# A change to a kernel

A Trainium2 kernel in raw Bass. Each change is traced through the code before it is run; then its result is given, and at the end why.

## The inputs

From the reference program:

~~~python
D_MODEL = 1024
BATCH = 1
SEQ = 256
DEPTH = 2
GRID_W = 64
CTX_LEN = 256
N_MIXERS = 3
N_MOD = 9
NORM_EPS = 1e-6
D_FF = 2816
FFT_GROUPS = 8
FFT_GROUP_W = D_MODEL // FFT_GROUPS
RET_HEADS = D_MODEL // 256
RET_DK = D_MODEL // RET_HEADS
RET_DV = 2 * RET_DK
RET_HK = RET_HEADS * RET_DK
RET_HV = RET_HEADS * RET_DV
RET_CHUNK = 128
ROPE_BASE = 10000.0
ROPE_FREQS = RET_DK // 4
S5_GROUP = 16
S5_GROUPS = D_MODEL // S5_GROUP
S5_STATE = 64
S5_DT_MIN = 0.001
S5_DT_MAX = 0.1
S5_C_STD = 0.5
N_FNET = (DEPTH + 2) // N_MIXERS
N_RET = (DEPTH + 1) // N_MIXERS
N_S5 = DEPTH // N_MIXERS
D_MIX = D_MODEL
SSD_INNER = D_MIX // 2
SSD_HEAD_DIM = 64
SSD_HEADS = SSD_INNER // SSD_HEAD_DIM
SSD_GROUPS = 2
SSD_STATE = 128
SSD_CONV = 4
SSD_CHUNK = 128
SSD_XBC = SSD_INNER + 2 * SSD_GROUPS * SSD_STATE
POOL_WIDTH = D_MIX // 4
POOL_GROUPS = 4
POOL_GROUP_DIM = POOL_WIDTH // POOL_GROUPS
ATTN_WIDTH = D_MIX - SSD_INNER - POOL_WIDTH
ATTN_HEAD_DIM = 64
ROPE_THETA = 500000.0
def setup_inputs(seed=0):
    out = dict(first_inputs(seed))
    for name, value in second_inputs(seed + 1).items():
        if name != "x":
            out[name + "_2"] = value
    return out
def setup_inputs(seed=0):
    import zlib
    import numpy as np
    out = dict(_drawn_inputs(seed))
    spreads = {}
    factors = {'norm_g': 3.113, 'conv_b_2': 4.713, 'd_skip_2': 2.803}
    for name, (base, spread) in spreads.items():
        noise = np.random.default_rng([zlib.crc32(name.encode()), seed]).standard_normal(out[name].shape)
        drawn = base * np.exp(spread * noise) if base else spread * noise
        out[name] = jnp.asarray(drawn.astype(out[name].dtype))
    for name, factor in factors.items():
        out[name] = (out[name] * factor).astype(out[name].dtype)
    return out
~~~

## The kernel

This version passes the check below. Parts that the changes do not touch are left out, as marked.

~~~python
import math
import numpy as np
import concourse.bass as bass
from concourse import mybir
from contextlib import ExitStack
P = 128
D = 1024
DT = D // P
SEQ = 256
NTOK = 2 * SEQ
DFF = 2816
FT = DFF // P
# ... lines 13 to 16 left out
RET_HEADS, RET_DK, RET_DV = 4, 256, 512
# ... lines 18 to 26 left out
def offsets(fields):
    at, out = 0, {}
# ... lines 29 to 73 left out
class Tally:
# ... lines 75 to 78 left out
    def add(self, stage):
# ... lines 80 to 98 left out
def host_tables():
# ... lines 100 to 109 left out
    grid_w, freqs = 64, RET_DK // 4
    inv = np.exp(-math.log(10000.0) * np.arange(freqs) / freqs)
    pos = np.stack([n // grid_w, n % grid_w])
    ang = inv[np.arange(P) % freqs][:, None, None] * pos[None]
# ... lines 114 to 119 left out
    swap = np.zeros((P, P), f)
    swap[np.arange(P) ^ freqs, np.arange(P)] = 1.0
    ret[:, 1536:1664] = swap
# ... lines 123 to 142 left out
TWO_FIELDS = [("tri", 512), ("band", 2048), ("cos", 256), ("sin", 256), ("mask", 512), ("swap", 128),
              ("ident", 128)]
TWO_AT, TWO_N = offsets(TWO_FIELDS)
def build(nc, T):
    f32, f32r = mybir.dt.float32, mybir.dt.float32r
    ALU, ACT = mybir.AluOpType, mybir.ActivationFunctionType
    AX = mybir.AxisListType.X
# ... lines 150 to 156 left out
    def stats(tokens, source, half=False, of="h"):
        c = {"stat": 1} if source == "gemm" else {"stat": 1, "sq": 4, "sum": 2}
        return Stage("stats", c, tokens=tokens, source=source, half=half)
# ... lines 160 to 163 left out
    def block1():
# ... lines 165 to 169 left out
        for i in range(2):
            for piece in range(3):
# ... lines 172 to 174 left out
                out.append(Stage("apply", {"xr": DT, "uhi": DT, "ulo": DT}, tokens=tokens, mod=True, piece=piece))
                if piece != 1:
                    j = piece // 2
                    ahead = {(0, 0): [(0, 1), (0, 2)], (0, 2): [(1, 0)], (1, 0): [(1, 1), (1, 2)], (1, 2): []}[i, piece]
                    w, at = T["ffn_w_in"][i, j], 0
# ... lines 180 to 183 left out
                    for n, src, after, brings in parts:
                        out.append(Gemm("up", n, [4, 4], two_halves(w, DFF, at), tokens, evac="swiglu",
                                        k_outer=at == 0, waits="ulo" if at == 0 else None, wide=True, first=at,
# ... lines 187 to 189 left out
                        at += n
# ... lines 191 to 199 left out
                else:
# ... lines 201 to 205 left out
                    out.append(Stage("retention", {"mix_lo": RET_HEADS}))
# ... lines 207 to 209 left out
        out.append(Stage("final", {"post": DT}))
        return out
    def block2(l):
# ... lines 213 to 215 left out
        def ffn(n, pre, post):
            gate, up = w(f"ff{n}_w_gate_2"), w(f"ff{n}_w_up_2")
            pick = lambda it, pair, k0, kt: rows((gate, up)[pair])[:, k0:k0 + kt, bass.ds(it * UCOLS, UCOLS)]
            return [Stage("gain", {"uhi": DT, "ulo": DT, "sq": 4, "sum": 2}, gain=pre),
# ... lines 220 to 223 left out
                    stats(SEQ, "gemm", half=True, of="f"), Stage("post", {"post": DT, "px": DT}, gain=post)]
        return ffn(1, "pre1", "post1") + [
            stats(SEQ, "post"), Stage("apply", {"xr": DT, "uhi": DT, "ulo": DT}, tokens=SEQ, gain="mix_pre"),
# ... lines 227 to 232 left out
            stats(SEQ, "gemm", of="f"), Stage("post", {"post": DT, "px": DT}, gain="mix_post")
# ... lines 234 to 237 left out
    with ctx:
# ... lines 239 to 243 left out
        def sem(name):
            return ctx.enter_context(nc.semaphore(name))
        h = sb("h", [P, DT, NTOK])
        f_out = h[:, :, SEQ:NTOK]
        u_hi, u_lo = sb("u_hi", [P, DT, NTOK], f32r), sb("u_lo", [P, DT, NTOK], f32r)
# ... lines 249 to 252 left out
        acc = sb("acc", [P, 2, NTOK])
        rstd = sb("rstd", [P, NTOK])
        tmp1, tmp2 = sb("tmp1", [P, 2, NTOK]), sb("tmp2", [P, 2, NTOK])
# ... lines 256 to 258 left out
        coef = sb("coef", [P, 3, DT, 2])
        cond_cols = sb("cond_cols", [P, 5 * DT * 4], f32r)
        cond_hi = cond_cols[:, :].rearrange("p (g k s x) -> p g k s x", g=5, s=2, x=2)
        root_of_eps = sb("root_of_eps", [P, 1])
        turned = sb("turned", [P, 2, 2, 32])
        cond = sb("cond", [P, DT, 2])
        eps = sb("eps", [P, 2])
        g_hi, g_lo = overlay([("g_hi", [P, FT, NTOK], f32r), ("g_lo", [P, FT, NTOK], f32r)])
        dft, dft_hi, dft_lo, ab_hi, ab_lo = overlay([
            ("dft", [P, 5, SEQ], f32), ("dft_hi", [P, 5, SEQ], f32r), ("dft_lo", [P, 5, SEQ], f32r),
            ("ab_hi", [P, 2, NTOK], f32r), ("ab_lo", [P, 2, NTOK], f32r)])
        rq, rk, rv, rg, rtab, decay, weighted, lgam = overlay([
# ... lines 271 to 277 stand in the diff
        rdelta = rtab[:, 1024:1536].rearrange("p (b n) -> p b n", b=2)
        rswap = rtab[:, 1536:1664]
        tab_spec = [("tables", [P, TWO_N], f32), ("poolw", [P, 2, P], f32), ("dtw", [P, 64], f32)]
        tables, poolw, dtw, g2_hi, g2_lo = overlay(tab_spec + [
            ("g2_hi", [P, FT, SEQ], f32r), ("g2_lo", [P, FT, SEQ], f32r)])
        (_, _, _, zs, xpad, cx, pool_u, att_v, qk, xtok, cb, seg, mixf, probs, probs_t, dtw_hi, dtw_lo,
         small) = overlay([(n + "_", s, d) for n, s, d in tab_spec] + [
             ("zs", [P, 4, SEQ], f32), ("xpad", [P, 8, SEQ + 3], f32), ("cx", [P, 8, SEQ], f32),
             ("pool_u", [P, 2, SEQ], f32), ("att_v", [P, 2, SEQ], f32), ("qk", [P, 4, SEQ], f32),
             ("xtok", [P, 2, SSD_INNER], f32), ("cb", [P, 4, SEQ], f32), ("seg", [P, 2, 2, SEQ], f32),
             ("mixf", [P, 8, SEQ], f32), ("probs", [P, 2, SEQ], f32), ("probs_t", [P, 2, SEQ], f32),
# ... lines 289 to 293 left out
        small_fields, _ = offsets([(n, 16) for n in """dt_in neg_abs e_dt s_den s_dt s2 series log1p dt da neg_a
                                                       acs mx neg_mx sums inv""".split()])
        def sm(name):
            return small[:, small_fields[name]:small_fields[name] + 16].rearrange("p (b n) -> p b n", b=2)
        ps = ctx.enter_context(nc.psum_tensor("ps", [P, 8, 512], f32))
        STAT = 4
# ... lines 300 to 338 left out
        post_scaled_ready = sem("post_scaled_ready")
        dft_hi_ready = sem("dft_hi_ready")
        dft_lo_ready = sem("dft_lo_ready")
        ab_ready = sem("ab_ready")
        ab_hi_ready = sem("ab_hi_ready")
        ab_lo_ready = sem("ab_lo_ready")
        f_ready = sem("f_ready")
        f_hi_ready = sem("f_hi_ready")
        f_lo_ready = sem("f_lo_ready")
        dve_order = sem("dve_order")
# ... lines 349 to 354 stand in the diff
        decay_exp_ready = sem("decay_exp_ready")
        decays_ready = sem("decays_ready")
        head_out_copied = sem("head_out_copied")
        head_squares_ready = sem("head_squares_ready")
        head_root_ready = sem("head_root_ready")
        decay_abs_ready = sem("decay_abs_ready")
        log_gamma_ready = sem("log_gamma_ready")
        roped = sem("roped")
        exponents_ready = sem("exponents_ready")
        weighted_ready = sem("weighted_ready")
        head_sums_ready = sem("head_sums_ready")
        centred_ready = sem("centred_ready")
        gated_ready = sem("gated_ready")
# ... lines 368 to 410 left out
        def begun(value):
            return not isinstance(value, int) or value > 0
        class Order:
# ... lines 414 to 421 left out
            def link(self, ins):
                self.n = self.n + 1
                self.k = self.k + 1 if hasattr(self, "k") else 0
                ins.then_inc(self.sem, 1)
                self.eng.wait_ge(self.sem, self.n)
        def operand(g, k):
            if g.more.get("view") == "ret":
                v = [t[:, :, :].rearrange("p a (b n) -> p (a b) n", n=SEQ) for t in (u_hi, u_lo)]
                return [x[:, k, 0:g.tokens] for x in v]
            pair = (u_hi, u_lo) if g.act == "u" else (g_hi, g_lo) if g.more["wide"] else (g2_hi, g2_lo)
# ... lines 432 to 444 left out
        def split_hi(act, g, t, it, u):
# ... lines 446 to 451 left out
            act.activation(w_hi[:, slot, 0:cols], raw[:, slot, 0:cols], ACT.Copy).then_inc(hi_ready, 1)
        def split_lo(dve, g, t, it, u):
# ... lines 454 to 456 left out
            dve.tensor_tensor(w_lo[:, slot, 0:cols], raw[:, slot, 0:cols], w_hi[:, slot, 0:cols].bitcast(f32),
                              ALU.subtract).then_inc(lo_ready, 1)
# ... lines 459 to 480 left out
        def dve_turn_rows(dve, g, t, it, r):
# ... lines 482 to 485 left out
            for q in range(4):
                part = slice(32 * q, 32 * q + 32)
                rows4 = ps[part, 4 + r % 2, 0:UCOLS].rearrange("p (j n) -> p j n", j=2)
                ins = dve.transpose(turned[part, r % 2, :, :], rows4[:, :, 32 * q:32 * q + 32])
# ... lines 490 to 492 left out
            four = turned[:, r % 2, :, 0:4].rearrange("p j (s x) -> p j s x", x=2)
            dve.tensor_tensor(mod[:, piece, bass.ds((it * g.riders + r) * 2 + j0, 2), :], four[:, :, :, 0],
                              four[:, :, :, 1], ALU.add).then_inc(parts_added, 1)
# ... lines 496 to 500 left out
        def act_evacuate(act, g, t, it, pair):
            done = read[pair]
            tile2 = bass.ds(it * 4 + 2 * pair, 2)
            if g.evac == "swiglu":
                if pair == 0:
                    if g.norm_after:
                        act.wait_ge(a_normed, it + t["normed"] + 1)
                        act.activation(tmp1[:, :, 0:g.tokens], tmp1[:, :, 0:g.tokens], ACT.Silu).then_inc(done, 1)
                    else:
# ... lines 510 to 512 left out
                        act.activation(tmp1[:, :, 0:g.tokens], blocks(g, 0), ACT.Silu).then_inc(done, 1)
                else:
                    act.wait_ge(banks23_read, it + t["pair"] + 1)
                    hi = g_hi if g.more["wide"] else g2_hi
                    act.activation(hi[:, bass.ds((it + g.first) * 2, 2), 0:g.tokens], tmp2[:, :, 0:g.tokens],
                                   ACT.Copy).then_inc(g_hi_ready, 1)
                return
            if g.squares:
                act.wait_ge(done, it + t["pair"] + 1)
                act_square(act, f_out if g.evac == "store" else h, g.tokens, 2 * it + pair, t)
                return
            complete(act, g, t, it, pair)
            func = ACT.Silu if g.evac in ("to_gate", "to_z") else ACT.Copy
            if g.evac == "to_v":
                src = ps[:, 2 * pair:2 * pair + 2, :].rearrange("p b (c n) -> p (b c) n", c=2)
                dst = rv[:, :, bass.ds(it * 2 * UCOLS + pair * UCOLS, UCOLS)]
# ... lines 529 to 535 left out
            else:
                to = {"to_q": rq, "to_k": rk, "to_gate": rg, "to_z": zs}[g.evac]
                src, dst = blocks(g, pair), to[:, tile2, 0:g.tokens]
            act.activation(dst, src, func).then_inc(done, 1)
        def dve_evacuate(dve, g, t, it, pair):
            done = read[pair]
            if g.evac == "swiglu":
                per_token = rstd[:, 0:g.tokens].unsqueeze(1).to_broadcast([P, 2, g.tokens])
                if pair == 0 and g.norm_after:
# ... lines 545 to 549 left out
                    dve.tensor_tensor(tmp1[:, :, 0:g.tokens], blocks(g, 0), per_token, ALU.mult
# ... lines 551 to 572 left out
            if g.evac == "store":
                complete(dve, g, t, it, pair)
                dve.tensor_copy(f_out[:, bass.ds(it * 4 + 2 * pair, 2), :], blocks(g, pair)).then_inc(done, 1)
# ... lines 576 to 635 left out
        def arrived(pe, g, t, k):
            what = g.more.get("waits")
            if what == "ulo":
                if begun(t["ulo"] - DT + k + 1):
                    pe.wait_ge(u_lo_ready, t["ulo"] - DT + k + 1)
# ... lines 641 to 645 left out
            elif what == "mix_lo" and k == 0:
                if begun(t["mix_lo"]):
                    pe.wait_ge(mix_lo_ready, t["mix_lo"])
        def act_square(act, source, n, m, t):
# ... lines 650 to 652 left out
            out = acc if first_pair else tmp1
            act.activation(out[:, :, 0:n], source[:, 2 * m:2 * m + 2, 0:n], ACT.Square
                           ).then_inc(squares_ready, 1)
        def dve_add_squares(dve, n, m, t):
# ... lines 657 to 659 left out
            dve.tensor_tensor(acc[:, :, 0:n], acc[:, :, 0:n], tmp1[:, :, 0:n], ALU.add).then_inc(sums_ready, 1)
        def act_load_root(act):
            act.activation(root_of_eps[:, :], eps[:, 0:1], ACT.Sqrt)
        def act_stats(act, g, t):
            src, n = g.more["source"], g.more["tokens"]
            for m in range(4 if src == "post" else 0):
                act.wait_ge(post_ready, t["post"] - DT + 2 * m + 2)
                act_square(act, h, n, m, t)
            act.wait_ge(stat_ready, t["stat"] + 1)
            four = 4.0 if g.more.get("half") else 1.0
            act.activation(rstd[:, 0:n], ps[:, STAT, 0:n], ACT.Sqrt, scale=four / D,
                           bias=eps[:, 1:2] if four == 4.0 else eps[:, 0:1]).then_inc(root_ready, 1)
        def dve_stats(dve, g, t):
# ... lines 673 to 677 left out
            dve.reciprocal(rstd[:, 0:n], rstd[:, 0:n]).then_inc(rstd_ready, 1)
        def pe_stats(pe, g, t):
# ... lines 680 to 684 left out
            for i in range(2):
                pe.matmul(ps[:, STAT, 0:n], ones[:, :], acc[:, i, 0:n], start=i == 0, stop=False)
            pe.wait_ge(squares_ready, squares)
            for i in range(2):
                ins = pe.matmul(ps[:, STAT, 0:n], ones[:, :], tmp1[:, i, 0:n], start=False, stop=i == 1)
            ins.then_inc(stat_ready, 1)
        def act_apply(act, g, t):
# ... lines 692 to 695 left out
            for k in range(DT):
# ... lines 697 to 699 left out
                for out in (tmp1[:, k % 2, :], u_hi[:, k, :]):
                    if g.more.get("mod"):
                        for s in range(n // SEQ):
                            tok = slice(s * SEQ, (s + 1) * SEQ)
                            ins = act.activation(out[:, tok], tmp2[:, k % 2, tok], ACT.Identity,
                                                 scale=coef[:, g.more["piece"], k, s:s + 1],
                                                 bias=mod[:, g.more["piece"], k, s:s + 1])
                    else:
                        ins = act.activation(out[:, 0:n], tmp2[:, k % 2, 0:n], ACT.Copy,
                                             scale=lv(g.more["gain"], k))
                ins.then_inc(u_hi_ready, 1)
        def act_gain(act, g, t):
            for k in range(DT):
                if begun(t["post"] - DT + k + 1):
                    act.wait_ge(post_ready, t["post"] - DT + k + 1)
                act.activation(u_hi[:, k, 0:SEQ], h[:, k, 0:SEQ], ACT.Copy, scale=lv(g.more["gain"], k)
# ... lines 716 to 718 left out
        def dve_gain(dve, g, t):
            for k in range(DT):
                dve.wait_ge(u_hi_ready, t["uhi"] + k + 1)
                dve.scalar_tensor_tensor(u_lo[:, k, 0:SEQ], h[:, k, 0:SEQ], lv(g.more["gain"], k),
                                         u_hi[:, k, 0:SEQ].bitcast(f32), ALU.mult, ALU.subtract
# ... lines 724 to 726 left out
        def dve_apply(dve, g, t):
# ... lines 728 to 730 left out
            def scaled(k):
                if begun(t["uhi"] + k - 1):
                    dve.wait_ge(u_hi_ready, t["uhi"] + k - 1)
                dve.tensor_tensor(tmp2[:, k % 2, 0:n], h[:, k, 0:n], rstd[:, 0:n], ALU.mult
                                  ).then_inc(scaled_ready, 1)
            scaled(0)
            for k in range(DT):
                if k + 1 < DT:
                    scaled(k + 1)
                dve.wait_ge(u_hi_ready, t["uhi"] + k + 1)
                dve.tensor_tensor(u_lo[:, k, 0:n], tmp1[:, k % 2, 0:n], u_hi[:, k, 0:n].bitcast(f32),
                                  ALU.subtract).then_inc(u_lo_ready, 1)
        def dve_post(dve, g, t, first=False):
            if begun(t["stat"]):
                dve.wait_ge(rstd_ready, t["stat"])
            for k in range(DT + 1):
                if k < DT:
                    if begun(t["post"] + k - 1):
                        dve.wait_ge(post_ready, t["post"] + k - 1)
                    dve.tensor_tensor(tmp2[:, k % 2, 0:SEQ], f_out[:, k, :], rstd[:, 0:SEQ], ALU.mult
                                      ).then_inc(post_scaled_ready, 1)
                if k > 0:
                    if begun(t["px"] + k):
                        dve.wait_ge(post_scaled_ready, t["px"] + k)
                    dve.scalar_tensor_tensor(h[:, k - 1, 0:SEQ], tmp2[:, (k - 1) % 2, 0:SEQ],
                                             lv(g.more["gain"], k - 1), h[:, k - 1, 0:SEQ], ALU.mult, ALU.add
                                             ).then_inc(post_ready, 1)
        def dve_coef(dve, g, t, order):
# ... lines 759 to 762 left out
            bias = vecs("b_mod", i * 72 + piece * 24 + j0, j1 - j0).unsqueeze(2).to_broadcast([P, j1 - j0, 2])
            order.link(dve.tensor_tensor(m[:, j0:j1, :], m[:, j0:j1, :], bias, ALU.add))
            if j1 == 24 and piece != 1:
                ins = dve.tensor_scalar(m[:, 16:24, :], m[:, 16:24, :], 0.5, None, ALU.mult)
            if j0 == 0:
                gain = vecs("norm_g", (i * 3 + piece) * 8, 8).unsqueeze(2).to_broadcast([P, DT, 2])
                ins = dve.scalar_tensor_tensor(c, m[:, 8:16, :], 1.0, gain, ALU.add, ALU.mult)
            ins.then_inc(coef_ready, 1)
        def log1p(dve, order, e, den, s, s2, r, out):
            order.link(dve.tensor_scalar(den, e, 2.0, None, ALU.add))
            order.link(dve.reciprocal(den, den))
            order.link(dve.tensor_tensor(s, e, den, ALU.mult))
            order.link(dve.tensor_tensor(s2, s, s, ALU.mult))
            order.link(dve.tensor_scalar(r, s2, LOG1P_TERMS[0], None, ALU.mult))
            for c in LOG1P_TERMS[1:]:
                order.link(dve.scalar_tensor_tensor(r, r, c, s2, ALU.add, ALU.mult))
            order.link(dve.scalar_tensor_tensor(out, r, 1.0, s, ALU.add, ALU.mult))
            order.link(dve.tensor_scalar(out, out, 2.0, None, ALU.mult))
        def pe_fourier(pe, t):
            def step1(j):
# ... lines 783 to 788 left out
                for tb in range(2):
                    tok = slice(s * SEQ + tb * P, s * SEQ + (tb + 1) * P)
                    for n, (a, w) in enumerate(((u_hi, dft_hi), (u_hi, dft_lo), (u_lo, dft_hi))):
# ... lines 792 to 794 left out
            def step2(j):
# ... lines 796 to 799 left out
                for tb in range(2):
                    for part in range(2):
                        cols = slice(tb * SEQ + part * P, tb * SEQ + (part + 1) * P)
                        for a, w in ((ab_hi, dft_hi), (ab_hi, dft_lo), (ab_lo, dft_hi)):
                            ins = pe.matmul(ps[:, j % 2, 0:SEQ], a[:, j % 2, cols], w[:, 1 + 2 * part + tb, :],
# ... lines 805 to 812 left out
        def act_fourier(act, t):
            act.wait_ge(dft_landed, 16)
            act.activation(dft_hi[:, :, :], dft[:, :, :], ACT.Copy).then_inc(dft_hi_ready, 1)
            def take_ab(j):
# ... lines 817 to 819 left out
                act.activation(ab_hi[:, j % 2, :], ps[:, 5 + j % 2, :], ACT.Copy).then_inc(ab_hi_ready, 1)
            take_ab(0)
            for j in range(16):
                if j + 1 < 16:
                    take_ab(j + 1)
                g, tok = j // 2, slice((j % 2) * SEQ, (j % 2 + 1) * SEQ)
                act.wait_ge(f_ready, j + 1)
                act.activation(u_hi[:, g, tok], ps[:, j % 2, 0:SEQ], ACT.Copy).then_inc(f_hi_ready, 1)
        def dve_fourier(dve, t):
            dve.wait_ge(dft_hi_ready, 1)
            dve.tensor_tensor(dft_lo[:, :, :], dft[:, :, :], dft_hi[:, :, :].bitcast(f32), ALU.subtract
                              ).then_inc(dft_lo_ready, 1)
            def take_ab(j):
                dve.wait_ge(ab_hi_ready, j + 1)
                dve.tensor_tensor(ab_lo[:, j % 2, :], ps[:, 5 + j % 2, :], ab_hi[:, j % 2, :].bitcast(f32),
                                  ALU.subtract).then_inc(ab_lo_ready, 1)
            take_ab(0)
            for j in range(16):
                if j + 1 < 16:
                    take_ab(j + 1)
                g, tok = j // 2, slice((j % 2) * SEQ, (j % 2 + 1) * SEQ)
                dve.wait_ge(f_hi_ready, j + 1)
                dve.tensor_tensor(u_lo[:, g, tok], ps[:, j % 2, 0:SEQ], u_hi[:, g, tok].bitcast(f32),
# ... lines 843 to 865 stand in the diff
                    for i in range(2):
                        ins = pe.matmul(ps[:, 5 + kb // 2, (kb % 2) * SEQ:(kb % 2 + 1) * SEQ],
# ... lines 868 to 918 stand in the diff
            dve.wait_ge(decay_exp_ready, 1)
            log1p(dve, order, LG["e"], LG["den"], LG["s"], LG["s2"], LG["r"], LG["log1p"])
            order.link(dve.scalar_tensor_tensor(LG["lg"], x, 0.0, LG["log1p"], ALU.min, ALU.subtract))
# ... lines 922 to 968 stand in the diff
        def pe_mixer(pe, t, l):
            if begun(t["pair"]):
                pe.wait_ge(banks01_read, t["pair"])
            if begun(t["pair"]):
                pe.wait_ge(banks23_read, t["pair"])
            pe.wait_ge(tables_landed, 16)
            pe.wait_ge(dtw_lo_ready, l + 1)
            for tb in range(2):
                for k in range(DT):
                    tok = slice(tb * P, (tb + 1) * P)
                    for n, (a, w) in enumerate(((u_hi, dtw_hi), (u_hi, dtw_lo), (u_lo, dtw_hi))):
                        ins = pe.matmul(ps[:, 5, tb * 8:tb * 8 + 8], a[:, k, tok], w[:, k * 8:k * 8 + 8],
                                        start=k == 0 and n == 0, stop=k == DT - 1 and n == 2)
            ins.then_inc(dt_ready, 1)
            for i in range(4):
                ins = pe.matmul(ps[:, 6 + i // 2, (i % 2) * SEQ:(i % 2 + 1) * SEQ], tab["swap"], qk[:, i, :],
# ... lines 985 to 1017 left out
            def ssd_sums(hd):
# ... lines 1019 to 1023 left out
                for sbk in range(2):
                    ins = pe.matmul(ps[:, 6 + hd % 2, 0:SEQ], sm("da")[:, sbk, hd:hd + 1].to_broadcast([P, P]),
# ... lines 1026 to 1036 left out
            def att_scores(a):
                r = slice((a % 2) * ATTN_DH, (a % 2 + 1) * ATTN_DH)
# ... lines 1039 to 1047 left out
            def att_out(a):
# ... lines 1049 to 1051 left out
                for nb in range(2):
                    for mb in range(2):
                        at = mb * SEQ + nb * P
                        ins = pe.matmul(ps[:, 4, at:at + P], probs[:, nb, mb * P:(mb + 1) * P], tab["ident"],
# ... lines 1056 to 1071 left out
            pe.matmul(ps[:, 6, 0:SEQ], ones[:, :], acc[:, 0, 0:SEQ], start=True, stop=True
                      ).then_inc(ssd_stat_ready, 1)
        def act_mixer(act, t, l):
            act.wait_ge(dtw_landed, 16 * (l + 1))
            act.activation(dtw_hi[:, :], dtw[:, :], ACT.Copy).then_inc(dtw_hi_ready, 1)
            for j in range(8):
                act.wait_ge(conv_sum_ready, 8 * l + j + 1)
                ins = act.activation(cx[:, j, :], cx[:, j, :], ACT.Silu, bias=lv("conv_b", j))
            ins.then_inc(conv_ready, 1)
            act.wait_ge(pool_mean_ready, l + 1)
            act.activation(mixf[:, 6:8, :], ps[:, 0, :].rearrange("p (b n) -> p b n", b=2), ACT.Copy
                           ).then_inc(pool_mean_copied, 1)
            act.wait_ge(dt_taken, l + 1)
            act.activation(sm("e_dt"), sm("neg_abs"), ACT.Exp)
            act.activation(sm("neg_a")[:, 0, :], lv("a_log", 0, 8), ACT.Exp).then_inc(dt_exp_ready, 1)
            act.wait_ge(xtok_ready, l + 1)
            act.activation(xtok[:, :, :], ps[:, 4:6, :], ACT.Copy).then_inc(xtok_copied, 1)
            act.wait_ge(pool_out_taken, l + 1)
            act.activation(u_hi[:, 4:6, 0:SEQ], mixf[:, 4:6, :], ACT.Copy).then_inc(mix_hi_ready, 1)
            for x in range(4):
                for hd in (2 * x, 2 * x + 1):
                    act.wait_ge(segment_taken, l * SSD_HEADS + hd + 1)
                    act.activation(seg[:, hd % 2, :, :], seg[:, hd % 2, :, :], ACT.Exp
                                   ).then_inc(segment_exp_ready, 1)
                act.wait_ge(max_ready, l * ATTN_HEADS + x + 1)
                for nb in range(2):
                    ins = act.activation(probs[:, nb, :], probs[:, nb, :], ACT.Exp, bias=sm("neg_mx")[:, 0, nb:nb + 1],
# ... lines 1099 to 1101 left out
                act.activation(probs_t[:, :, :], ps[:, 4, :].rearrange("p (b n) -> p b n", b=2), ACT.Copy
                               ).then_inc(probs_t_copied, 1)
            act.wait_ge(att_out_ready, (l + 1) * ATTN_HEADS)
            act.activation(mixf[:, 6:8, :], ps[:, 5, :].rearrange("p (b n) -> p b n", b=2), ACT.Copy
                           ).then_inc(att_copied, 1)
            act.activation(u_hi[:, 6:8, 0:SEQ], ps[:, 5, :].rearrange("p (b n) -> p b n", b=2), ACT.Copy
                           ).then_inc(mix_hi_ready, 1)
            squares = xtok[:, :, :].rearrange("p a (b n) -> p (a b) n", b=2)
            act.wait_ge(y_gated, l + 1)
            act.activation(squares, mixf[:, 0:4, :], ACT.Square).then_inc(ssd_squares_ready, 1)
            act.wait_ge(ssd_stat_ready, l + 1)
            act.activation(rstd[:, 0:SEQ], ps[:, 6, 0:SEQ], ACT.Sqrt, scale=1.0 / SSD_INNER, bias=eps[:, 0:1]
                           ).then_inc(ssd_root_ready, 1)
            act.wait_ge(y_normed, l + 1)
            act.activation(u_hi[:, 0:4, 0:SEQ], mixf[:, 0:4, :], ACT.Copy).then_inc(mix_hi_ready, 1)
        def dve_mixer(dve, t, l, order):
            dve.wait_ge(dtw_hi_ready, l + 1)
            dve.tensor_tensor(dtw_lo[:, :], dtw[:, :], dtw_hi[:, :].bitcast(f32), ALU.subtract
# ... lines 1120 to 1124 left out
            order.link(dve.memset(xpad[:, :, 0:3], 0.0))
            for i in range(4):
                for j in range(8):
# ... lines 1128 to 1130 left out
                    else:
                        ins = dve.scalar_tensor_tensor(cx[:, j, :], xpad[:, j, i:i + SEQ], w, cx[:, j, :], ALU.mult,
                                                       ALU.add)
                    if i == 3:
                        ins.then_inc(conv_sum_ready, 1)
                    elif j == 7:
                        order.link(ins)
            dve.wait_ge(dt_ready, l + 1)
            heads = lambda name: lv(name, 0, 8).unsqueeze(1).to_broadcast([P, 2, 8])
            order.link(dve.tensor_tensor(sm("dt_in"), ps[:, 5, 0:16].rearrange("p (b n) -> p b n", b=2),
                                         heads("dt_bias"), ALU.add))
# ... lines 1142 to 1145 left out
            order.link(dve.scalar_tensor_tensor(sm("dt"), sm("dt_in"), 0.0, sm("log1p"), ALU.max, ALU.add))
            dve.scalar_tensor_tensor(sm("da"), sm("dt"), -1.0, sm("neg_a")[:, 0:1, :].to_broadcast([P, 2, 8]),
# ... lines 1148 to 1150 left out
            both = lambda name: tab[name].unsqueeze(1).to_broadcast([P, 2, SEQ])
            for i in range(2):
                part = tmp2[:, i, :].rearrange("p (b n) -> p b n", b=2)
                dve.tensor_tensor(part, ps[:, 6 + i, :].rearrange("p (b n) -> p b n", b=2), both("sin"), ALU.mult)
                order.link(dve.tensor_tensor(qk[:, 2 * i:2 * i + 2, :], qk[:, 2 * i:2 * i + 2, :], both("cos"),
                                             ALU.mult))
                ins = dve.tensor_tensor(qk[:, 2 * i:2 * i + 2, :], qk[:, 2 * i:2 * i + 2, :], part, ALU.add)
# ... lines 1158 to 1168 left out
            def split(a, b, n):
                dve.wait_ge(mix_hi_ready, RET_HEADS + 3 * l + n)
                dve.tensor_tensor(u_lo[:, a:b, 0:SEQ], mixf[:, a:b, :], u_hi[:, a:b, 0:SEQ].bitcast(f32),
                                  ALU.subtract).then_inc(mix_lo_ready, 1)
# ... lines 1173 to 1204 left out
                    ins = dve.tensor_scalar(probs[:, nb, :], probs[:, nb, :], sm("inv")[:, 0, nb:nb + 1], None,
                                            ALU.mult)
# ... lines 1207 to 1251 left out
        def _(pool):
            pool.memset(ones[:, :], 1.0)
            pool.memset(eps[:, 0:1], EPS)
            pool.memset(eps[:, 1:2], 4.0 * EPS).then_inc(setup_ready, 1)
# ... lines 1256 to 1419 left out
def kernel(**inputs):
# ... lines 1421 to 1453 left out
    T = {k: nc.dram_tensor("in_" + k, v.shape, f, kind="ExternalInput").ap() for k, v in arrays.items()}
    T["outT"] = nc.dram_tensor("outT", (D, SEQ), f, kind="ExternalOutput").ap()
# ... lines 1456 to 1458 left out
~~~

## The check

Each version is built for the chip and then run in the instruction-level simulator with its race detector on. The run must end, and the outputs must be finite and agree with the reference within bounds. A version can fail by a data race, a semaphore race, a deadlock, NaN or inf, wrong values, a read of memory that it has not written, or a refusal by the build. The simulator fills memory that was never written with NaN and refuses most reads of bytes that still belong to an earlier tile. The race detector takes semaphore waits and drains, with what follows from them, as order. Queue order serves between TensorE's matmuls and transposes, except in the row-tile case below; on another engine it does not order a compute instruction's write after an earlier compute instruction's read, whatever the distance. It also counts as data races, when nothing orders them, two engines on one PSUM bank and 32-partition quadrant, reads included; two matmuls from different row tiles of one tiling mode into one bank and quadrant; and two Pool instructions in which different Q7 cores both read or both write the same 16 partitions, the cores being counted from each operand's start partition. A wait on an engine's compute instruction covers its earlier compute instructions. Most reads of SBUF or PSUM bytes last written under another tensor's name are refused, padding included.

## Change 1, to the kernel above

~~~diff
--- before.py
+++ after.py
@@ -271,7 +271,8 @@
             ("rq", [P, DT, SEQ], f32), ("rk", [P, DT, NTOK], f32), ("rv", [P, 4, 2 * D], f32),
             ("rg", [P, 16, SEQ], f32), ("rtab", [P, 1664], f32), ("decay_w", [P, 4, SEQ], f32),
             ("weighted", [P, 4, SEQ], f32), ("lgam", [P, 64], f32)])
-        ro = tmp1[:, :, :].rearrange("p a (b n) -> p (a b) n", n=SEQ)
+        ro = (tmp1[:, :, :].rearrange("p a (b n) -> p (a b) n", n=SEQ), f_out[:, 4:8, :])
+        past_decay, rotated = f_out[:, 0:2, :], f_out[:, 2:4, :]
         rt = tmp2[:, :, :].rearrange("p a (b n) -> p (a b) n", n=SEQ)
         rcos = rtab[:, 0:512].rearrange("p (r n) -> p r n", r=2)
         rsin = rtab[:, 512:1024].rearrange("p (r n) -> p r n", r=2)
@@ -349,6 +350,7 @@
         mix_hi_ready = sem("mix_hi_ready")
         mix_lo_ready = sem("mix_lo_ready")
         swapped = sem("swapped")
+        swap_taken = sem("swap_taken")
         scores_ready = sem("scores_ready")
         head_out_ready = sem("head_out_ready")
         head_stat_ready = sem("head_stat_ready")
@@ -843,23 +845,28 @@
                                   ALU.subtract).then_inc(f_lo_ready, 1)
         LG = {n: lgam[:, 8 * i:8 * i + 8] for i, n in
               enumerate("neg_abs e den s s2 r log1p lg".split())}
-        def rope_tile(j):
-            return rq[:, j, 0:SEQ] if j < DT else rk[:, j - DT, 0:SEQ]
+        def rope_pair(hd, i):
+            return (rq, rk)[i][:, 2 * hd:2 * hd + 2, 0:SEQ]
         def ret_view(tensor):
             return tensor[:, :, :].rearrange("p a (b n) -> p (a b) n", n=SEQ)
+        def head_banks(hd):
+            return ps[:, 2 * (hd % 2):2 * (hd % 2) + 2, :]
         def pe_retention(pe, t):
             if begun(t["pair"]):
                 pe.wait_ge(banks01_read, t["pair"])
             if begun(t["pair"]):
                 pe.wait_ge(banks23_read, t["pair"])
             pe.wait_ge(ret_landed, 16)
-            for j in range(2 * DT):
-                if begun(j - 1):
-                    pe.wait_ge(roped, j - 1)
-                pe.matmul(ps[:, 5 + j % 2, 0:SEQ], rswap, rope_tile(j), start=True, stop=True
-                          ).then_inc(swapped, 1)
+            def swap(hd):
+                for i in range(2):
+                    if begun(2 * hd + i):
+                        pe.wait_ge(swap_taken, 2 * hd + i)
+                    for half in range(2):
+                        ins = pe.matmul(ps[:, 7, half * SEQ:(half + 1) * SEQ], rswap, rope_pair(hd, i)[:, half, :],
+                                        start=True, stop=True)
+                    ins.then_inc(swapped, 1)
             def scores(hd):
-                pe.wait_ge(roped, 2 * DT)
+                pe.wait_ge(roped, 2 * hd + 2)
                 if begun(hd):
                     pe.wait_ge(weighted_ready, hd)
                 for kb in range(4):
@@ -868,51 +875,118 @@
                                         rk[:, 2 * hd + i, kb * P:(kb + 1) * P], rq[:, 2 * hd + i, :],
                                         start=i == 0, stop=i == 1)
                 ins.then_inc(scores_ready, 1)
-            scores(0)
-            for hd in range(RET_HEADS):
+            def head_out(hd):
                 pe.wait_ge(weighted_ready, hd + 1)
-                if begun(hd):
-                    pe.wait_ge(head_out_copied, hd)
+                if begun(hd - 1):
+                    pe.wait_ge(head_out_copied, hd - 1)
                 for dv in range(4):
                     for kb in range(4):
                         at = hd * RET_DV + dv * P
-                        ins = pe.matmul(ps[:, dv // 2, (dv % 2) * SEQ:(dv % 2 + 1) * SEQ], rv[:, kb, at:at + P],
-                                        weighted[:, kb, :], start=kb == 0, stop=kb == 3)
+                        ins = pe.matmul(head_banks(hd)[:, dv // 2, (dv % 2) * SEQ:(dv % 2 + 1) * SEQ],
+                                        rv[:, kb, at:at + P], weighted[:, kb, :], start=kb == 0, stop=kb == 3)
                 ins.then_inc(head_out_ready, 1)
-                if hd + 1 < RET_HEADS:
-                    scores(hd + 1)
+            def head_stats(hd):
                 for i in range(2):
                     pe.wait_ge(head_sums_ready, 2 * hd + i + 1)
                     pe.matmul(ps[:, STAT, 0:SEQ], ones[:, :], acc[:, 0, 0:SEQ], start=True, stop=True
                               ).then_inc(head_stat_ready, 1)
+            swap(0)
+            scores(0)
+            swap(1)
+            for hd in range(RET_HEADS):
+                head_out(hd)
+                if hd + 1 < RET_HEADS:
+                    scores(hd + 1)
+                if hd > 0:
+                    head_stats(hd - 1)
+                if hd + 2 < RET_HEADS:
+                    swap(hd + 2)
+            head_stats(RET_HEADS - 1)
         def act_retention(act, t):
+            def decays(hd):
+                act.wait_ge(exponents_ready, hd + 1)
+                act.activation(decay[:, 0:2, :], decay[:, 0:2, :], ACT.Exp)
+                act.activation(decay[:, 2:4, :], rdelta, ACT.Exp, scale=lgam[:, 56 + hd:57 + hd],
+                               bias=lgam[:, 40 + hd:41 + hd])
+                act.activation(past_decay, rdelta, ACT.Exp, scale=lgam[:, 36 + hd:37 + hd],
+                               bias=lgam[:, 44 + hd:45 + hd]).then_inc(decays_ready, 1)
+            def copy_out(hd):
+                act.wait_ge(head_out_ready, hd + 1)
+                if begun(hd - 1):
+                    act.wait_ge(mix_lo_ready, hd - 1)
+                act.activation(ro[hd % 2], head_banks(hd).rearrange("p a (b n) -> p (a b) n", b=2), ACT.Copy
+                               ).then_inc(head_out_copied, 1)
+            def norm(hd):
+                act.wait_ge(centred_ready, hd + 1)
+                act.activation(rt, ro[hd % 2], ACT.Square).then_inc(head_squares_ready, 1)
+                act.wait_ge(head_stat_ready, 2 * hd + 2)
+                act.activation(rstd[:, 0:SEQ], ps[:, STAT, 0:SEQ], ACT.Sqrt, scale=1.0 / RET_DV, bias=eps[:, 0:1]
+                               ).then_inc(head_root_ready, 1)
+                act.wait_ge(gated_ready, hd + 1)
+                act.activation(ret_view(u_hi)[:, 4 * hd:4 * hd + 4, :], ro[hd % 2], ACT.Copy
+                               ).then_inc(mix_hi_ready, 1)
             act.wait_ge(vec_landed, 16)
             act.wait_ge(decay_abs_ready, 1)
             act.activation(LG["e"], LG["neg_abs"], ACT.Exp).then_inc(decay_exp_ready, 1)
             act.wait_ge(log_gamma_ready, 1)
             act.wait_ge(ret_landed, 16)
-            for hd in range(RET_HEADS):
-                act.wait_ge(exponents_ready, hd + 1)
-                act.activation(decay[:, 0:2, :], decay[:, 0:2, :], ACT.Exp)
-                act.activation(decay[:, 2:4, :], rdelta, ACT.Exp, scale=lgam[:, 56 + hd:57 + hd],
-                               bias=lgam[:, 40 + hd:41 + hd])
-                act.activation(rt[:, 2:4, :], rdelta, ACT.Exp, scale=lgam[:, 36 + hd:37 + hd],
-                               bias=lgam[:, 44 + hd:45 + hd]).then_inc(decays_ready, 1)
-                act.wait_ge(head_out_ready, hd + 1)
+            decays(0)
+            decays(1)
+            copy_out(0)
+            for hd in range(1, RET_HEADS):
+                if hd + 1 < RET_HEADS:
+                    decays(hd + 1)
+                norm(hd - 1)
+                copy_out(hd)
+            norm(RET_HEADS - 1)
+        def dve_retention(dve, t, order):
+            def exponents(hd):
                 if begun(hd):
-                    act.wait_ge(mix_lo_ready, hd)
-                act.activation(ro, ps[:, 0:2, :].rearrange("p a (b n) -> p (a b) n", b=2), ACT.Copy
-                               ).then_inc(head_out_copied, 1)
-                act.wait_ge(centred_ready, hd + 1)
-                act.activation(rt, ro, ACT.Square).then_inc(head_squares_ready, 1)
-                if begun(2 * hd + 2):
-                    act.wait_ge(head_stat_ready, 2 * hd + 2)
-                act.activation(rstd[:, 0:SEQ], ps[:, STAT, 0:SEQ], ACT.Sqrt, scale=1.0 / RET_DV, bias=eps[:, 0:1]
-                               ).then_inc(head_root_ready, 1)
-                act.wait_ge(gated_ready, hd + 1)
-                act.activation(ret_view(u_hi)[:, 4 * hd:4 * hd + 4, :], ro, ACT.Copy
-                               ).then_inc(mix_hi_ready, 1)
-        def dve_retention(dve, t, order):
+                    dve.wait_ge(weighted_ready, hd)
+                dve.tensor_scalar(decay[:, 0:2, :], rdelta, 0.0, lgam[:, 56 + hd:57 + hd], ALU.max, ALU.mult)
+                order.link(dve.tensor_scalar(rotated, rdelta, 0.0, lgam[:, 36 + hd:37 + hd], ALU.min, ALU.mult))
+                dve.tensor_tensor(decay[:, 0:2, :], decay[:, 0:2, :], rotated, ALU.add
+                                  ).then_inc(exponents_ready, 1)
+            def rotate(hd):
+                for i in range(2):
+                    dve.wait_ge(swapped, 2 * hd + i + 1)
+                    if begun(2 * hd + i):
+                        dve.wait_ge(roped, 2 * hd + i)
+                    dve.wait_ge(exponents_ready, min(hd + 1, RET_HEADS))
+                    dve.tensor_tensor(rotated, ps[:, 7, :].rearrange("p (b n) -> p b n", b=2), rsin, ALU.mult
+                                      ).then_inc(swap_taken, 1)
+                    order.link(dve.tensor_tensor(rope_pair(hd, i), rope_pair(hd, i), rcos, ALU.mult))
+                    dve.tensor_tensor(rope_pair(hd, i), rope_pair(hd, i), rotated, ALU.add).then_inc(roped, 1)
+            def weigh(hd):
+                dve.wait_ge(decays_ready, hd + 1)
+                order.link(dve.tensor_tensor(decay[:, 2:4, :], decay[:, 2:4, :], past_decay, ALU.add))
+                dve.wait_ge(scores_ready, hd + 1)
+                if begun(hd):
+                    dve.wait_ge(head_out_ready, hd)
+                dve.scalar_tensor_tensor(weighted[:, :, :], ps[:, 5:7, :].rearrange("p a (b n) -> p (a b) n", b=2),
+                                         RET_DK ** -0.5, decay[:, :, :], ALU.mult, ALU.mult
+                                         ).then_inc(weighted_ready, 1)
+            def norm(hd):
+                o = ro[hd % 2]
+                dve.wait_ge(head_out_copied, hd + 1)
+                dve.tensor_reduce(acc[:, 0, 0:SEQ], o.rearrange("p t n -> p n t"), AX, ALU.add
+                                  ).then_inc(head_sums_ready, 1)
+                dve.wait_ge(head_stat_ready, 2 * hd + 1)
+                mean = ps[:, STAT, 0:SEQ].unsqueeze(1).to_broadcast([P, 4, SEQ])
+                dve.scalar_tensor_tensor(o, mean, -1.0 / RET_DV, o, ALU.mult, ALU.add
+                                         ).then_inc(centred_ready, 1)
+                dve.wait_ge(head_squares_ready, hd + 1)
+                dve.tensor_reduce(acc[:, 0, 0:SEQ], rt.rearrange("p t n -> p n t"), AX, ALU.add
+                                  ).then_inc(head_sums_ready, 1)
+                order.link(dve.tensor_tensor(o, o, rg[:, 4 * hd:4 * hd + 4, :], ALU.mult))
+                dve.wait_ge(head_root_ready, hd + 1)
+                order.link(dve.reciprocal(rstd[:, 0:SEQ], rstd[:, 0:SEQ]))
+                dve.tensor_tensor(o, o, rstd[:, 0:SEQ].unsqueeze(1).to_broadcast([P, 4, SEQ]), ALU.mult
+                                  ).then_inc(gated_ready, 1)
+                dve.wait_ge(mix_hi_ready, hd + 1)
+                four = slice(4 * hd, 4 * hd + 4)
+                dve.tensor_tensor(ret_view(u_lo)[:, four, :], o, ret_view(u_hi)[:, four, :].bitcast(f32),
+                                  ALU.subtract).then_inc(mix_lo_ready, 1)
             x = vecs("decay", 0, 8)
             dve.scalar_tensor_tensor(LG["neg_abs"], x, -1.0, x, ALU.mult, ALU.min
                                      ).then_inc(decay_abs_ready, 1)
@@ -922,47 +996,20 @@
             order.link(dve.tensor_scalar(lgam[:, 32:40], LG["lg"], -1.0, None, ALU.mult))
             dve.tensor_scalar(lgam[:, 40:48], LG["lg"], float(SEQ), None, ALU.mult
                               ).then_inc(log_gamma_ready, 1)
+            dve.wait_ge(log_gamma_ready, 1)
             dve.wait_ge(ret_landed, 16)
-            for j in range(2 * DT):
-                dve.wait_ge(swapped, j + 1)
-                part = tmp2[:, j % 2, 0:SEQ]
-                if begun(j - 1):
-                    dve.wait_ge(roped, j - 1)
-                dve.tensor_tensor(part, ps[:, 5 + j % 2, 0:SEQ], rsin[:, j % 2, :], ALU.mult)
-                order.link(dve.tensor_tensor(rope_tile(j), rope_tile(j), rcos[:, j % 2, :], ALU.mult))
-                dve.tensor_tensor(rope_tile(j), rope_tile(j), part, ALU.add).then_inc(roped, 1)
-            for hd in range(RET_HEADS):
-                dve.tensor_scalar(decay[:, 0:2, :], rdelta, 0.0, lgam[:, 56 + hd:57 + hd], ALU.max, ALU.mult)
-                order.link(dve.tensor_scalar(rt[:, 0:2, :], rdelta, 0.0, lgam[:, 36 + hd:37 + hd], ALU.min,
-                                             ALU.mult))
-                dve.tensor_tensor(decay[:, 0:2, :], decay[:, 0:2, :], rt[:, 0:2, :], ALU.add
-                                  ).then_inc(exponents_ready, 1)
-                dve.wait_ge(decays_ready, hd + 1)
-                order.link(dve.tensor_tensor(decay[:, 2:4, :], decay[:, 2:4, :], rt[:, 2:4, :], ALU.add))
-                dve.wait_ge(scores_ready, hd + 1)
-                dve.scalar_tensor_tensor(weighted[:, :, :], ps[:, 5:7, :].rearrange("p a (b n) -> p (a b) n", b=2),
-                                         RET_DK ** -0.5, decay[:, :, :], ALU.mult, ALU.mult
-                                         ).then_inc(weighted_ready, 1)
-                dve.wait_ge(head_out_copied, hd + 1)
-                dve.tensor_reduce(acc[:, 0, 0:SEQ], ro.rearrange("p t n -> p n t"), AX, ALU.add
-                                  ).then_inc(head_sums_ready, 1)
-                dve.wait_ge(head_stat_ready, 2 * hd + 1)
-                mean = ps[:, STAT, 0:SEQ].unsqueeze(1).to_broadcast([P, 4, SEQ])
-                dve.scalar_tensor_tensor(ro, mean, -1.0 / RET_DV, ro, ALU.mult, ALU.add
-                                         ).then_inc(centred_ready, 1)
-                dve.wait_ge(head_squares_ready, hd + 1)
-                dve.tensor_reduce(acc[:, 0, 0:SEQ], rt.rearrange("p t n -> p n t"), AX, ALU.add
-                                  ).then_inc(head_sums_ready, 1)
-                dve.wait_ge(head_root_ready, hd + 1)
-                order.link(dve.reciprocal(rstd[:, 0:SEQ], rstd[:, 0:SEQ]))
-                inv = rstd[:, 0:SEQ].unsqueeze(1).to_broadcast([P, 4, SEQ])
-                order.link(dve.tensor_tensor(ro, ro, inv, ALU.mult))
-                dve.tensor_tensor(ro, ro, rg[:, 4 * hd:4 * hd + 4, :], ALU.mult
-                                  ).then_inc(gated_ready, 1)
-                dve.wait_ge(mix_hi_ready, hd + 1)
-                four = slice(4 * hd, 4 * hd + 4)
-                dve.tensor_tensor(ret_view(u_lo)[:, four, :], ro, ret_view(u_hi)[:, four, :].bitcast(f32),
-                                  ALU.subtract).then_inc(mix_lo_ready, 1)
+            exponents(0)
+            rotate(0)
+            weigh(0)
+            exponents(1)
+            rotate(1)
+            for hd in range(1, RET_HEADS):
+                weigh(hd)
+                if hd + 1 < RET_HEADS:
+                    exponents(hd + 1)
+                    rotate(hd + 1)
+                norm(hd - 1)
+            norm(RET_HEADS - 1)
         HD2 = SSD_INNER // SSD_HEADS
         def head_y(hd):
             return ps[(hd % 2) * HD2:(hd % 2 + 1) * HD2, hd // 4, ((hd // 2) % 2) * SEQ:((hd // 2) % 2 + 1) * SEQ]
~~~

### Trace

1. The hunks in order.
 - Hunk 1: `ro` becomes a pair (`tmp1` view, `f_out[:, 4:8, :]`). `past_decay` = `f_out[:, 0:2, :]` and `rotated` = `f_out[:, 2:4, :]`.
 - Hunk 2: new semaphore `swap_taken`.
 - Hunk 3, PE: swaps go in pairs into bank 7. Head outputs alternate banks 0-1 and 2-3. Statistics run one head late.
 - Hunk 3, ACT: `decays`, `copy_out`, `norm`, reordered.
 - Hunk 3, DVE: `exponents`, `rotate`, `weigh`, `norm`, with the gate multiply ahead of the reciprocal.
 - Hunk 4: the old DVE loops are replaced by the new schedule, plus a wait on `log_gamma_ready`.

2. Shapes and coverage. `rope_pair(hd, i)` is `(rq, rk)[i][:, 2*hd:2*hd+2, 0:SEQ]`, [128, 2, 256]. Heads 0 to 3 cover tiles 0 to 7 of both tensors, the same 16 tiles as before. The old sine index was `j % 2`; the new operand pairs tile 2hd+r with `rsin[:, r]`, which is the same. `ps[:, 7, :]` viewed as (2, 256) matches halves written at columns 0 and 256. The second swap matmul has `start=True`, which clears the bits and leaves the data of the first, already finished half, as the Trainium skill's PSUM page says. Each output is 256 fp32 columns inside one bank.

3. Are the borrowed `f_out` bytes live? `f_out` is `h[:, :, SEQ:NTOK]`. Retention queries have only SEQ columns, and `dve_post` updates `h[:, k-1, 0:SEQ]` while reading `f_out` as the projection's result. The second half of `h` is therefore to be overwritten by the next `store` gemm anyway. Its last readers before retention are in `dve_apply`, ahead of this stage. The exact token counts of the stages are left out. Inside the borrowed range, tiles 0-1, 2-3 and 4-7 are disjoint. First use is always a write: `order.link(dve.tensor_scalar(rotated, ...))`, ACT's `past_decay`, and ACT's `copy_out(1)`.

4. Does the schedule lock? First trips:
 - DVE `exponents(0)` gives exponents_ready 1. PE `swap(0)`, i=0, gives swapped 1. DVE gives swap_taken 1, roped 1. PE i=1 waits swap_taken 1 and gives swapped 2. DVE reaches swap_taken 2, roped 2.
 - PE `scores(0)` needs roped 2. ACT `decays(0)` needs exponents_ready 1. DVE `weigh(0)` gives weighted_ready 1.
 - PE `swap(1)` needs swap_taken 2, then 3. DVE `exponents(1)` and `rotate(1)` supply roped 4. PE `head_out(0)`, `scores(1)` (roped 4, weighted 1), `swap(2)` (swap_taken 4, then 5).
 - DVE `weigh(1)` needs decays_ready 2 (ACT, exponents_ready 2), scores_ready 2, head_out_ready 1. Then `rotate(2)` reaches roped 6.

5. Middle trip. DVE `norm(0)` waits head_out_copied 1; ACT's `copy_out(0)` needs only head_out_ready 1. PE at hd=1 runs `head_out(1)` (weighted 2), `scores(2)` (roped 6, weighted 2), `head_stats(0)`, then `swap(3)`. ACT runs `decays(2)` on exponents_ready 3, issued by DVE before `norm(0)`, then `norm(0)` and `copy_out(1)`. PE's `head_out(2)` waits head_out_copied 1. DVE `weigh(2)` waits decays 3, scores 3, head_out 2; none depends on a later DVE instruction.

6. Last trip. ACT `decays(3)` waits exponents_ready 4, sent before DVE `norm(1)`. DVE `weigh(3)` waits scores_ready 4 and head_out_ready 3. PE `scores(3)` needs roped 8 and weighted 3. PE `head_out(3)` waits head_out_copied 2. `copy_out(3)` waits mix_lo_ready 2, then the tail `head_stats(3)` and both norms finish. Every wait has an earlier producer.

7. Can bank 7 or banks 5-6 collide? PE rewrites bank 7 only after `swap_taken` reaches 2hd+i, the increment on the DVE read itself. Scores(hd) wait weighted_ready hd, on the DVE read of banks 5-6. Bank 4: DVE's mean read precedes its second sum, on which PE's second write waits. ACT's root read precedes head_root_ready, which DVE awaits before the next head's first sum. Banks 0-1 for head 2 wait head_out_copied 1, and banks 2-3 for head 3 wait 2.

8. Could `rotated` be overwritten while still read? DVE queue order does not help here. Within `rotate`, i=1 waits roped 2hd+1, the adder's completion. At i=0 the wait is `exponents_ready` hd+1, which covers the exponent add. `exponents(hd)` waits weighted_ready hd, on an instruction later than the preceding `rotate`'s last add. The first multiply's result is covered by the link on the second.

9. Decay buffers. `exponents(hd)` overwrites `decay[:, 0:2]` after weighted_ready hd, so `weigh(hd-1)` is done. ACT's `decays(hd)` waits exponents_ready hd+1, behind that same DVE wait, so tiles 2:4 and `past_decay` are free. `weigh` overwrites `weighted` after head_out_ready hd, so PE's reads are over.

10. Norm buffers. `copy_out(2)` waits mix_lo_ready 1, the final DVE read of head 0's `ro[0]`; DVE had awaited ACT's `mix_hi_ready` copy. `copy_out(3)` does likewise for `ro[1]`. `rt` now belongs to norms alone, and ACT's next square follows centred_ready of the next head, after DVE's reduction. The in-place gate multiply follows head_squares_ready, so ACT's read of `o` is finished and the squares are taken before gating, as required. Scaling and gating commute. `acc` is rewritten only after head_stat_ready 2hd+1, or after head_root_ready, which implies 2hd+2. `rstd` is rewritten after gated_ready of the previous head.

11. Was `lgam` ready for DVE's own scalar reads? The Trainium skill's VectorE page warns that a pointer scalar just written can be stale. `dve.wait_ge(log_gamma_ready, 1)` now stands before `exponents(0)`; columns 32-39 are linked, and the wait covers earlier writes.

12. After retention, the next gemm could write banks 2-3, newly used here. `arrived` with "mix_lo" waits `t["mix_lo"]` at k == 0; all four head increments follow every bank read. Totals of mix_hi_ready and mix_lo_ready remain 4, matching `RET_HEADS + 3 * l + n`. However `swapped` and `roped` now end at 8 instead of 16. Whether the mixer or a DMA queue waits on their totals lies in omitted lines (985 onward and 1256 onward). No printed line does.

13. Operand legality: each DVE instruction has at most one PSUM tensor input, both SBUF inputs start at partition 0, and no Pool operand changes. SBUF does not grow.

14. Weighing: no printed line shows a fault. The riskiest new access is `rotated` in `f_out`, shared by exponents and rotation; `dve.wait_ge(exponents_ready, min(hd + 1, RET_HEADS))` and the roped wait close it. The residual risk is an unseen user of the halved semaphore totals. The forecast is a pass.

Verdict before the run: it passes the check (chance of passing: 85 in 100).

### Result

The version passed the check.

## Why change 1 passed

A near version deadlocked:

~~~text
DeadlockException: Deadlock detected!
simulate(): machine quiescent with 36 timeline(s) still parked — deadlock:
  core 0 I-14707: parked on SemWait { wait: SyncWait { sync_type: semaphore, id: 148, ant_name: Some("swap_taken"), wait_mode: sem_ge_imm, wait_value: Some(7), wait_reg: None }, receive_overhead_ns: 29 }
  core 0 I-18923: parked on SemWait { wait: SyncWait { sync_type: semaphore, id: 96, ant_name: Some("barrier_Pool_Activation_PE_DVE_SP_gather"), wait_mode: sem_ge_imm, wait_value: Some(4), wait_reg: None }, receive_overhead_ns: 8 }
[cut]
~~~

From that version to this one:

~~~diff
--- before.py
+++ after.py
@@ -898,8 +898,8 @@
                 if hd + 1 < RET_HEADS:
                     scores(hd + 1)
+                if hd > 0:
+                    head_stats(hd - 1)
                 if hd + 2 < RET_HEADS:
                     swap(hd + 2)
-                if hd > 0:
-                    head_stats(hd - 1)
             head_stats(RET_HEADS - 1)
         def act_retention(act, t):
~~~

The weak point is PE's order in its hd=1 trip. PE's `swap(3)` waits `swap_taken` 6, then 7. Value 7 comes from DVE's `rotate(3)`. DVE issues `rotate(3)` only after finishing `norm(0)`, since its hd=1 trip ends with `norm(hd - 1)`.

`norm(0)` holds at `dve.wait_ge(head_stat_ready, 2 * hd + 1)`, that is 1, and only `head_stats(0)` on PE supplies it. In this version `head_stats(hd - 1)` stands before `swap(hd + 2)`. PE therefore serves both sums of head 0 first; ACT reaches its own `norm(0)` because exponents_ready 3 comes from `exponents(2)`, ahead of DVE's `norm(0)`. DVE then goes on to `rotate(3)`.

The near version put `swap(hd + 2)` first. PE stopped at `swap_taken` 7, the value in the message, while by the code DVE was held at `head_stat_ready` 1. That closes a cycle of two in-order engines. The message names only PE's side of it in its printed part; the DVE side is traced from the code. The hd=0 trip is harmless, having no head statistics. The deciding rule, from the code, is that an instruction queued behind a blocked wait cannot release it.

On a chip. No chip run of this version is shown, and a pass in the simulator leaves that open.

The trace in hindsight. The forecast was right. Steps 4 and 5 decided it: step 5 gives PE's hd=1 order as `head_stats(0)`, then `swap(3)`. It never states that the reverse order deadlocks, since `swap_taken` 7 lies behind DVE's `norm(0)`.

Step 1 is false at "Hunk 4: the old DVE loops are replaced": the diff has five hunks and those loops go in the fifth; the ACT and DVE functions, and PE's `head_out` and `head_stats`, are in the fourth, not "Hunk 3".

Step 3 on the last readers of `f_out`, and step 12 on the totals of `swapped` and `roped`, 8 where 16 stood, rested partly on left-out lines. The pass settles both doubts for the simulator.

To carry over. When a software-pipelined change reorders helpers on two in-order engines, take each helper that stops midway for a handshake and check that what the other engine needs to reach that handshake is not queued behind it.
